# A change to a kernel

A Trainium2 kernel in Tile. Each change is traced through the code before it is run; then its result is given, and at the end why.

## The inputs

From the reference program:

~~~python
D_MODEL = 2048
BATCH = 1
SEQ = 512
DEPTH = 1
N_MIXERS = 4
PLE_DIM = 256
EPS = 1e-6
BLOCK = 128
SWA_HEADS = 32
SWA_KV_HEADS = 4
SWA_HEAD_DIM = 64
SWA_GROUP = SWA_HEADS // SWA_KV_HEADS
SWA_WIDTH = SWA_HEADS * SWA_HEAD_DIM
SWA_KV_WIDTH = SWA_KV_HEADS * SWA_HEAD_DIM
WINDOW = 128
REL_BUCKETS = 32
REL_MAX_DIST = 128
CONV_WIDTH = D_MODEL
CONV_TAPS = 3
SSM_WIDTH = D_MODEL
SSM_GROUP = 16
SSM_STATE = 64
SSM_GROUPS = SSM_WIDTH // SSM_GROUP
DT_MIN = 1e-3
DT_MAX = 1e-1
FOX_HEADS = 32
FOX_HEAD_DIM = 64
FOX_WIDTH = FOX_HEADS * FOX_HEAD_DIM
kernel_name = 'hybrid_swa_conv_s5_fox_trunk'
~~~

The reference program's inputs, by name, type and shape:

~~~text
x: float32 [1, 512, 2048]
p: float32 [1, 1, 512, 256]
norm_g: float32 [1, 2048]
final_g: float32 [2048]
rel_bias: float32 [32, 32]
swa_w_in: float32 [1, 2048, 4608]
swa_w_out: float32 [1, 2048, 2048]
swa_sinks: float32 [1, 32]
conv_w_in: float32 [0, 2048, 8192]
conv_kernel: float32 [0, 3, 2048]
conv_w_out: float32 [0, 2048, 2048]
ssm_w_in: float32 [0, 2048, 4096]
ssm_lam_re: float32 [0, 128, 64]
ssm_lam_im: float32 [0, 128, 64]
ssm_log_dt: float32 [0, 128]
ssm_b_re: float32 [0, 128, 64, 16]
ssm_b_im: float32 [0, 128, 64, 16]
ssm_c_re: float32 [0, 128, 16, 64]
ssm_c_im: float32 [0, 128, 16, 64]
ssm_d: float32 [0, 2048]
ssm_w_glu: float32 [0, 2048, 4096]
ssm_b_glu: float32 [0, 4096]
ssm_w_out: float32 [0, 2048, 2048]
fox_w_in: float32 [0, 2048, 8192]
fox_w_fg: float32 [0, 2048, 32]
fox_b_fg: float32 [0, 32]
fox_w_out: float32 [0, 2048, 2048]
ple_proj: float32 [1, 256, 2048]
ple_norm: float32 [1, 2048]
ple_gate: float32 [1, 2048, 2048]
~~~

## The kernel

This version passes the check below. Parts that the changes do not touch are left out, as marked.

~~~python
from contextlib import ExitStack
from functools import partial as partial_of
import numpy as np
import concourse.bass as bass
import concourse.tile as tile
from concourse import mybir
from concourse.masks import make_identity
from concourse._compat import with_exitstack
F32 = mybir.dt.float32
F32R = mybir.dt.float32r
AF = mybir.ActivationFunctionType
ALU = mybir.AluOpType
AX = mybir.AxisListType
PSUM = bass.MemoryType.PSUM
D = 2048
S = 512
P = 128
KC = D // P
NB = S // P
HEADS = 32
KVH = 4
HD = 64
PAIRS = HEADS // 2
GROUP = HEADS // KVH
HB = P // 2
QB = P // GROUP
STEP = 2 * QB
STEPS = S // STEP
BUCKETS = 32
MAX_DIST = 128
WINDOW = 128
PLE = 256
EPS = 1e-6
MASKED = -3.0e38
TOEP = 384
WARM = 34
PAD = 32
def bucket_of(dist):
    exact = BUCKETS // 2
    d = np.maximum(dist, 1).astype(np.float32)
    large = exact + (
        np.log(d / exact) / np.log(MAX_DIST / exact) * (BUCKETS - exact)
    ).astype(np.int32)
    large = np.minimum(large, BUCKETS - 1)
    return np.where(dist < exact, dist, large).astype(np.int32)
@with_exitstack
def trunk_kernel(ctx: ExitStack, tc: tile.TileContext, a: dict):
    nc = tc.nc
    def pool(name, bufs=1, **kw):
        return ctx.enter_context(tc.tile_pool(name=name, bufs=bufs, **kw))
    ctx.enter_context(tc.manual_schedule(engines={mybir.EngineType.PE, mybir.EngineType.SP}))
    const = pool("const")
    psum = pool("psum", bufs=2, space=PSUM)
    banks_s = ExitStack()
    others = {"s": banks_s.enter_context(tc.tile_pool(name="psum_s", bufs=2, space=PSUM))}
    const.tile([P, PAD], F32, name="pad")
    pn = const.tile([P, KC], F32, name="pn")
    whole = pool("whole", bufs=4)
    wpool = pool("wpool", bufs=3)
    acts = pool("acts", bufs=KC // 2)
    mid = ExitStack()
    more = mid.enter_context(tc.tile_pool(name="more", bufs=KC // 2))
    def quarter(name):
        return whole.tile([P, 4, S], F32, tag="quarter", name=name)
    def bank(name, tag):
        return others.get(tag, psum).tile([P, 512], F32, tag=tag, name=name)
    WE = 1024
    class Weights:
        def __init__(self):
            self.srcs, self.raw, self.made, self.open = [], [], [], []
        def add(self, src):
            self.srcs.append(src)
        def load(self, upto):
            for i in range(len(self.raw), upto):
                self.raw.append(wpool.tile([P, WE], F32, tag="wraw", name=f"wraw{i}"))
                nc.sync.dma_start(self.raw[i], self.srcs[i])
        def high(self):
            i = len(self.made)
            self.load(min(i + 3, len(self.srcs)))
            hi, lo = (wpool.tile([P, WE], F32R, tag=f"w{v}", name=f"w{v}{i}") for v in ("hi", "lo"))
            nc.scalar.copy(hi, self.raw[i])
            self.made.append(tuple(t.rearrange("p (k c) -> p k c", k=8) for t in (hi, lo)))
            self.open.append((lo, self.raw[i], hi))
        def low(self):
            lo, raw, hi = self.open.pop(0)
            nc.vector.tensor_sub(lo, raw, hi.bitcast(F32))
        def split(self):
            self.high()
            self.low()
    W = Weights()
    def mm3(ps, sh, sl, mh, ml, first, last, more=False):
        nc.tensor.matmul(ps, sh, mh, start=first, stop=False, skip_group_check=more)
        nc.tensor.matmul(ps, sh, ml, start=False, stop=False, skip_group_check=more)
        nc.tensor.matmul(ps, sl, mh, start=False, stop=last, skip_group_check=more)
    sinkb = const.tile([P, KVH], F32, name="sinkb")
    ident = const.tile([P, P], F32, name="ident")
    make_identity(nc, ident)
    kvq = mid.enter_context(tc.tile_pool(name="kvq", bufs=1))
    rb = kvq.tile([P, S], F32, name="rb")
    pre = ExitStack()
    start_pool = pre.enter_context(tc.tile_pool(name="start", bufs=3))
    w0s = {0: start_pool.tile([P, 768], F32, tag="w0", name="w0_0")}
    nc.scalar.dma_start(w0s[0][:, 512:], a["w_first"][0][:, 512:])
    warm = const.tile([P, 1], F32, name="warm")
    nc.vector.memset(warm, 1.0)
    nc.scalar.activation(warm, warm, AF.Sqrt)
    ones = nc.const_aps.tensor(1.0, [P, P], mybir.dt.bfloat16)
    warm_ps = bank("warm_ps", "p")
    for _ in range(WARM):
# ... lines 110 to 114 left out
    rstd1 = const.tile([P, NB], F32, name="rstd1")
    ssq1 = const.tile([P, NB], F32, name="ssq1")
    def run(gen):
        for _ in gen:
            pass
    def rsqrt_mean(out, ssq, n, nm):
        w = out.shape[-1]
        ms = const.tile([P, w], F32, name=f"ms_{nm}")
        rt = const.tile([P, w], F32, name=f"rt_{nm}")
        y = const.tile([P, w], F32, name=f"y_{nm}")
        t = const.tile([P, w], F32, name=f"t_{nm}")
# ... lines 126 to 140 left out
    for k in range(KC):
        both = start_pool.tile([P, 2, 768], F32R, tag="w0s", name=f"w0s{k}")
        wh, wl = both[:, 0], both[:, 1]
        xg = start_pool.tile([P, S + 1], F32, tag="xr", name=f"xr{k}")
        nc.sync.dma_start(xg, a["xT"][k * P : (k + 1) * P, :])
        xr, g1 = xg[:, :S], xg[:, S:]
        w0 = w0s[0] if k == 0 else start_pool.tile([P, 768], F32, tag="w0", name=f"w0_{k}")
# ... lines 148 to 151 left out
        h = room.tile([P, S], F32R, tag="ah", name=f"xh{k}")
        l = room.tile([P, S], F32R, tag="al", name=f"xl{k}")
# ... lines 154 to 202 left out
    def evac_q(c, ps):
        kv, u = divmod(c, 4)
        for n in range(2):
            if u == 0:
                raw_q[kv, n] = kvq.tile([P, 4, S // 2], F32, tag="rawq", name=f"rawq{kv}_{n}", bufs=3)
            here = slice(n * (S // 2), (n + 1) * (S // 2))
            nc.vector.tensor_mul(raw_q[kv, n][:, u], ps[:, here], rb[:, here])
    def make_q(n, e, lo):
        kv, b = divmod(n, NB)
        if (e, lo) == (0, False):
            Q[n] = kvq.tile([P, P // QB, GROUP, QB], F32R, tag="q", name=f"q{n}", bufs=2)
        q = Q[n]
        halves = slice(0, 64), slice(64, 128)
        src = raw_q[kv, b // 2][:, :, b % 2 * P : b % 2 * P + P].rearrange("p u (g q) -> p g u q", q=QB)
        at = q.rearrange("p g (u e) q -> p g u e q", e=2)
        if not lo:
            nc.scalar.copy(at[halves[e], :, :, e], src[halves[e]])
        else:
            nc.vector.tensor_sub(at[halves[1 - e], :, :, e], src[halves[e]], at[halves[e], :, :, e].bitcast(F32))
    for c in range(2):
        evac_q(c, q_ps[c])
    kt = [kvq.tile([P, S], F32, name=f"kt{t}") for t in range(2)]
    K = {}
    def scaled_key(t):
        nc.vector.scalar_tensor_tensor(
            out=kt[t], in0=kt_ps[t], scalar=HD ** -0.5, in1=rb, op0=ALU.mult, op1=ALU.mult
        )
    def make_key(h, lo):
        t, e = divmod(h, 2)
        if not lo:
            K[h] = kvq.tile([P, 2, S], F32R, tag="k", name=f"k{h}", bufs=2)
        k = K[h]
        same = slice(64 * e, 64 * e + 64)
        for o in (slice(0, 64), slice(64, 128)):
            if not lo:
                nc.scalar.copy(k[o, 0], kt[t][same])
            else:
                nc.vector.tensor_sub(k[o, 1], kt[t][same], k[same, 0].bitcast(F32))
    heads = lambda v: v.rearrange("p (h d) -> p h d", h=KVH)
    V = [kvq.tile([P, KVH, 2, HD], F32R, name=f"V{t}") for t in range(NB)]
    def split(dst, v):
        nc.scalar.copy(dst[:, :, 0, :], heads(v))
        nc.vector.tensor_sub(dst[:, :, 1, :], heads(v), dst[:, :, 0, :].bitcast(F32))
# ... lines 246 to 264 left out
    for b in range(exact, BUCKETS):
        d = np.nonzero(bk == b)[0]
        if len(d):
            lo, n = P - 1 + int(d.min()), len(d)
            nc.gpsimd.tensor_copy(tvec[:, lo : lo + n], relb[:, b : b + 1].to_broadcast([HEADS, n]))
    tdram = tc.dram_tile([HEADS, TOEP], F32, name="tdram")
    nc.gpsimd.dma_start(tdram, tvec)
    pre.close()
    banks_s.close()
    spsum = mid.enter_context(tc.tile_pool(name="psum_w", bufs=1, space=PSUM))
    apool = mid.enter_context(tc.tile_pool(name="attn", bufs=1, reuse_waits="tile"))
    U, T, PT, O, gates, biases = {}, {}, {}, {}, {}, {}
    DV = apool.tile([P, NB - 1, 2, KVH * 2 * HD], F32R, name="DV")
    diffs = {}
    def make_diff(n):
        if n == 1:
            diffs["all"] = quarter("diffs").rearrange("p k t -> p (k t)")
        w = KVH * HD
        v = values[0] if n == 3 else diffs["all"][:, 3 * S + (n - 1) * w : 3 * S + n * w]
        lower, upper = slice(0, HB), slice(HB, P)
        nc.gpsimd.tensor_sub(v[lower], values[n][lower], values[n - 1][lower])
        nc.gpsimd.tensor_sub(v[upper], values[n - 1][upper], values[n][upper])
        dst = diffs["all"][:, (n - 1) * S : n * S].bitcast(F32R)
        split(dst.rearrange("p (h l d) -> p h l d", h=KVH, l=2), v)
    def spread_diff(n):
        src = diffs["all"][:, (n - 1) * S : n * S]
        for b in range(2):
            for o in range(2):
                nc.sync.dma_start(DV[HB * o : HB * o + HB, n - 1, b].bitcast(F32), src[HB * b : HB * b + HB])
    def first_chores(i):
        if i == 0:
            for n in range(1, NB):
                make_diff(n)
        if 1 <= i < NB:
            split(V[i], values[i])
            spread_diff(i)
    def load_bias(kv):
        biases[kv] = apool.tile([P, P + HB], F32, tag="bias", name=f"bias{kv}", bufs=2)
        for h in range(GROUP):
            src = bass.AP(
                tensor=tdram.tensor, offset=tdram.offset + (GROUP * kv + h) * TOEP + HB, ap=[[1, QB], [1, P + HB]]
            )
            nc.sync.dma_start(biases[kv][QB * h : QB * h + QB], src)
    def where(i):
        kv, j = divmod(i, STEPS)
        g, half = divmod(j, 2)
        return kv, j, g, 2 * half
    def scores(i):
        kv, j, g, s = where(i)
        if j == 8 and kv + 1 < KVH:
            load_bias(kv + 1)
        key = K[kv]
        q = Q[i // 4]
        s_ps = SP[i] = spsum.tile([P, 2, S], F32, tag="w", name=f"s{i}")
        n = (HB, P)[g] if g < 2 else P + QB
        for u in range(2):
            st = q[:, (2 * i + u) % (P // QB)].rearrange("p h q -> p (h q)")
            first = 0 if g < 2 else (g - 2) * HB + (s + u) * QB
            nc.tensor.matmul(s_ps[:, u, : 2 * n], st, key[:, :, first : first + n], start=True, stop=True)
    SP = {}
    def place(i):
# ... lines 326 to 328 left out
        t = T[i] = apool.tile([P, 2, 4 + P + HB], F32, tag="t", name=f"t{i}", bufs=4)
# ... lines 330 to 340 left out
    def views(i):
        t, odd = T[i], where(i)[2] % 2
        return (t[:, :, 65:194], t[:, :, 65:193]) if odd else (t[:, :, 0:129], t[:, :, 1:129])
    def biased(i):
        kv, j, g, s = where(i)
        odd = g % 2
        n = (HB, P)[g] if g < 2 else P + QB
        t, s_ps, bias = T[i], SP.pop(i), biases[kv][:, ::-1]
        seen, pr = views(i)
        if g < 2:
# ... lines 351 to 365 left out
        sm = SM[i] = apool.tile([P, 8], F32, tag="sm", name=f"sm{i}", bufs=4)
        nc.vector.tensor_reduce(sm[:, 0:2], seen, axis=AX.X, op=ALU.max, negate=True)
    SM = {}
    def exps(i):
        seen, sm = views(i)[0], SM[i]
        for u in range(2):
            su = seen[:, u, :]
            nc.scalar.activation(su, su, AF.Exp, bias=sm[:, u : u + 1], accum_out=sm[:, 2 + u : 3 + u])
    def inverse(i):
        nc.vector.reciprocal(SM[i][:, 4:6], SM[i][:, 2:4])
    def shares(i):
        pr, sm = views(i)[1], SM.pop(i)
        for u in range(2):
            nc.scalar.mul(pr[:, u], pr[:, u], sm[:, 4 + u : 5 + u])
    def turn(i):
        pr = views(i)[1]
        T.pop(i)
        pt = PT[i] = bank(f"pt{i}", "t")[:, :256]
        for u in range(2):
            nc.tensor.transpose(pt[:, u * P : (u + 1) * P], pr[:, u, :], ident)
    def high(i):
        r = R[i] = apool.tile([P, 2, 256], F32R, tag="r", name=f"r{i}", bufs=2)
        nc.scalar.copy(r[:, 0], PT[i])
    R = {}
    def low(i):
# ... lines 391 to 394 left out
        if g >= 2:
            own = apool.tile([P, 256], F32R, tag="own", name=f"own{i}", bufs=2)
# ... lines 397 to 407 left out
    def weigh(i):
# ... lines 409 to 411 left out
        if j == 0:
            U[kv] = apool.tile([P, 4, S], F32, tag="u", name=f"u{kv}", bufs=2)
# ... lines 414 to 418 left out
        for low in range(2):
            nc.tensor.matmul(out, first, r[:, low], start=low == 0, stop=own is None and low == 1)
        if own is not None:
            nc.tensor.matmul(
                out, DV[:, n - 1, b, kv * 2 * HD : (kv + 1) * 2 * HD], own, start=False, stop=True
            )
    sides = [(slice(0, 64), slice(64, 128)), (slice(64, 128), slice(0, 64))]
    TMP = {}
    def cross(i):
        kv, j, g, s = where(i)
        if s:
            tmp = TMP[i] = apool.tile([P, 4, 4, QB], F32, tag="tmp", name=f"tmp{i}", bufs=1)
            for e, (o, x) in enumerate(sides):
                nc.scalar.copy(tmp[o], O[kv][x, :, :, e, :])
    def merge(i):
        kv, j, g, s = where(i)
        if s:
            tmp, ops = TMP.pop(i), O[kv]
            dst = U[kv][:, :, g * HB : (g + 1) * HB].rearrange("p u (g q) -> p g u q", q=QB)
            for e, (o, x) in enumerate(sides):
                nc.vector.tensor_add(dst[o], ops[o, :, :, e, :], tmp[o])
        if j == STEPS - 1:
            for c in range(4 * kv, 4 * kv + 4):
                weighed.add(c)
                if c in open_gates:
                    due.append(c)
    weighed, open_gates, due = set(), set(), []
    ah, al = {}, {}
    def gate_value():
        c = due.pop(0)
        src = gates[c // 4][:, c % 4, :]
        nc.vector.scalar_tensor_tensor(
            out=src, in0=src, scalar=0.5, in1=U[c // 4][:, c % 4], op0=ALU.mult, op1=ALU.mult
        )
    def evac_gate(c, ps):
        if c % 4 == 0:
            gates[c // 4] = quarter(f"gate{c // 4}")
        g = gates[c // 4][:, c % 4, :]
        nc.vector.tensor_mul(g, ps, rb)
        nc.scalar.activation(ps, g, AF.Tanh, scale=0.5)
        def rest():
            nc.vector.scalar_tensor_tensor(out=g, in0=ps, scalar=1.0, in1=g, op0=ALU.add, op1=ALU.mult)
            open_gates.add(c)
            if c in weighed:
                due.append(c)
        fill.append((None, rest))
    fill = []
    def blk(t):
        return slice(t * P, (t + 1) * P)
    rooms = []
    ORDER_OUT, ORDER_PLE = (1, 7, 2, 6, 5, 3, 4), (2, 7, 1, 6, 5, 3, 4)
    summed, copies, adds = {}, [], []
    def block(nm, r, c, jj, m):
        return a[nm][2 * (c - 1) + jj, 4 * (r - 1) + m]
    SUMS = [("w_out", 7), ("w_out", 5), ("w_out", 6), ("ple_gate", 7), ("ple_gate", 5)]
    small = {}
    def small_piece(kh, jj, i):
        return block("w_out", 2, 1, jj, 2 * kh + i)
    def small_sum(q, first, more):
        for i in range(2):
            t = small[q, i] = tc.dram_tile([P, WE], F32, name=f"small_{q}_{i}")
            copies.append((t, first(i)))
            adds.append((t, more(i)))
# ... lines 482 to 494 left out
    SUM_STEPS = 2 * len(copies) + 6
    def sum_weights(i):
        if i % 2 == 0 and i // 2 < len(copies):
            nc.sync.dma_start(*copies[i // 2])
        elif i % 2 == 1 and 0 <= i // 2 - 3 < len(adds):
            nc.gpsimd.dma_start(*adds[i // 2 - 3], accum_op=ALU.add, max_dma_last_dim=8192)
    class Pieces:
        def __init__(self):
            self.specs, self.base, self.made, self.grown, self.due = [], {}, {}, {}, []
            self.aside, self.first4, self.last4 = set(), 0, 0
        def add(self, kind, srcs, key=None):
            self.specs.append((kind, srcs, key))
        def _prepare(self, i):
            kind, src, key = self.specs[i]
            if kind == "grow":
                t = self.grown[key]
                nc.gpsimd.dma_start(t, src, accum_op=ALU.add)
            else:
                if kind == "seed":
                    t = self.grown[key] = rooms[0].tile([P, WE], F32, tag="grown", name=f"grown{i}", bufs=8)
                else:
                    t = wpool.tile([P, WE], F32, tag="wraw", name=f"braw{i}")
                nc.sync.dma_start(t.rearrange("p (k c) -> p k c", k=2) if kind == "proj" else t, src)
            self.base[i] = t
        def _split(self, i):
# ... lines 520 to 523 left out
            else:
                hi = wpool.tile([P, WE], F32R, tag="whi", name=f"bhi{i}")
                lo = wpool.tile([P, WE], F32R, tag="wlo", name=f"blo{i}")
# ... lines 527 to 531 left out
        def split_last(self, k, hi, lo):
            i = len(self.specs) - 8 + k
            raw = self.base.pop(i)
            nc.scalar.copy(hi, raw)
            nc.vector.tensor_sub(lo, raw, hi.bitcast(F32))
            self.made[i] = tuple([t[:, :512], t[:, 512:]] for t in (hi, lo))
        done = 0
        def ahead(self, i):
            last = len(self.specs) - 9
            for n in range(max(i, 0), min(i + 6, last) + 1):
                kind = self.specs[n][0]
                if n not in self.base and n >= self.done and kind not in ("grow", "part") and (kind == "seed" or n <= i + (4 if self.first4 <= i < self.last4 - 2 else 3)):
                    self._prepare(n)
            while self.done <= min(i + (3 if self.first4 <= i < self.last4 - 2 else 2), last):
                self._split(self.done)
                self.done += 1
        def get(self, i):
            self.ahead(i)
            kind, _, key = self.specs[i]
            if kind in ("seed", "grow"):
                n = next((n for n in range(i + 1, len(self.specs)) if self.specs[n][2] == key), None)
                if n is not None:
                    self.due.append((i + 6, partial_of(self._prepare, n)))
                elif key[0] == inside.nm:
                    self.due.append((i + GROW, partial_of(inside.grow, key)))
            while self.due and self.due[0][0] <= i:
                self.due.pop(0)[1]()
            return self.made.pop(i)
    B = Pieces()
    GROW = 4
    FOURTH = 14, 68
    FINAL_G = 6
    ORDER_IN = (1, 7, 6, 2, 5, 4, 3)
    class Inside:
        def __init__(self, nm):
            self.nm, self.made = nm, {}
        def grow(self, key):
            nm, jj, m = key
            nc.gpsimd.dma_start(B.grown[key], block(nm, 2, 1, jj, m), accum_op=ALU.add)
        def begin(self):
            s7 = rooms[0].tile([P, 2, 2, 512], F32, tag="partial", name="sum7", bufs=2)
            self.s7 = s7.rearrange("p i k c -> p i (k c)")
            self.t = {(kh, jj, i): B.grown[self.nm, jj, 2 * kh + i] for kh in range(2) for jj in range(2) for i in range(2)}
        def sums(self):
            for i in range(2):
                nc.gpsimd.dma_start(self.s7[:, i], self.t[1, 1, i])
                yield
            for i in range(2):
                self.grow_by(self.s7[:, i], self.t[0, 1, i])
                yield
            for i in range(2):
                self.grow_by(self.t[0, 1, i], self.t[0, 0, i])
                yield
        def grow_by(self, out, more):
            nc.gpsimd.dma_start(out, more, accum_op=ALU.add)
        def raw(self, q, i):
            if q == 7:
                return self.s7[:, i]
            return self.t[{1: (0, 0), 6: (0, 0), 5: (0, 1), 2: (1, 0), 4: (1, 0), 3: (1, 1)}[q] + (i,)]
        def split(self, q, i):
            if q == 1:
                self.grow_by(self.t[0, 0, i], self.s7[:, i])
            elif q == 2:
                self.grow_by(self.t[1, 0, i], self.t[0, 0, i])
        def forms(self):
            v = lambda r, c: gates[2 + c][:, :, 256 + r * P : 256 + (r + 1) * P]
            v11, v12, v21, v22 = v(0, 0), v(0, 1), v(1, 0), v(1, 1)
            for q in ORDER_IN:
# ... lines 600 to 605 left out
                fh = acts.tile([P, 4, P], F32R, tag="ah", name=f"ih{q}")
                fl = acts.tile([P, 4, P], F32R, tag="al", name=f"il{q}")
# ... lines 608 to 640 left out
    SHARED = [(3, 0, 0), (3, 0, 1), "n", (3, 0, 2), "n", "n", (3, 0, 3), "n", (3, 1, 0), "n", "n", (3, 1, 1), "n", "n", (3, 1, 2), (3, 1, 3)]
    SHARED += ["n"] * (14 - SHARED.count("n"))
    OUT = [(p, jj, m) for p in (1, 7) for jj in range(2) for m in range(4)]
# ... lines 644 to 650 left out
    OUT += SHARED
    def add_stage(nm, order):
        at = {}
        if nm == inside.nm:
            parts = [(q, i) for q in ORDER_IN for i in range(2)]
            smalls = [(q, i) for q in ORDER_IN for i in range(2)]
            for step in OUT:
                if step == "m":
                    q, i = smalls.pop(0)
                    raw = {1: (0, 0), 2: (1, 0), 3: (1, 1)}.get(q)
                    B.add("one", small_piece(*raw, i) if raw else small[q, i])
                    continue
                if step == "n":
                    B.add("part", inside, parts.pop(0))
                    continue
                p, jj, m = step
                if (nm, p) in SUMS:
                    src = summed[nm, p, jj, m]
# ... lines 669 to 672 left out
        def add_embeds(p, jj):
            if nm == "ple_gate" and p in (1, 5, 3, 4):
                j = jj + 2 * (p in (5, 3))
                B.add("proj", a["ple_proj"].rearrange("(k p) d -> p k d", p=P)[:, :, j * 512 : (j + 1) * 512])
        for p in order:
            for jj in range(2):
                if nm == "ple_gate" and (p, jj) == (4, 0):
                    for v in range(2):
                        at["e", v] = len(B.specs)
                        add_embeds(p, v)
                at[p, jj] = len(B.specs)
                for m in range(4):
                    if (nm, p) in SUMS:
# ... lines 686 to 696 left out
    class Forms:
        def __init__(self, quarters, nm):
            self.q, self.nm, self.made = quarters, nm, {}
        def steps(self, p):
            self.made[p] = []
            for h in range(2):
                a11, a21 = self.q[h][:, :, :256], self.q[h][:, :, 256:]
                a12, a22 = self.q[2 + h][:, :, :256], self.q[2 + h][:, :, 256:]
                if self.nm == "o":
                    src, sub = {
                        1: (a11, None), 7: (a11, (a21, a11)), 2: (a12, None), 6: (a11, (a22, a11)),
                        5: (a21, (a21, a22)), 3: (a12, (a12, a11)), 4: (a22, None),
                    }[p]
                else:
                    src, sub = {
                        2: (a12, None), 7: (a21, (a21, a11)), 1: (a11, None), 6: (a21, (a22, a21)),
                        5: (a11, (a11, a21)), 3: (a12, (a12, a21)), 4: (a22, None),
                    }[p]
                if sub:
                    nc.vector.tensor_sub(src, *sub)
                    yield
                for n in range(2):
                    v = src[:, 2 * n : 2 * n + 2]
                    fh = acts.tile([P, 2, 256], F32R, tag="ah", name=f"fh{self.nm}{p}_{h}{n}")
                    fl = acts.tile([P, 2, 256], F32R, tag="al", name=f"fl{self.nm}{p}_{h}{n}")
                    if p == 1:
                        nc.scalar.mul(fh, v, -1.0)
                        nc.vector.scalar_tensor_tensor(
                            out=fl, in0=v, scalar=-1.0, in1=fh.bitcast(F32), op0=ALU.mult, op1=ALU.subtract
                        )
                    else:
                        nc.scalar.copy(fh, v)
                        nc.vector.tensor_sub(fl, v, fh.bitcast(F32))
                    self.made[p].append((fh, fl))
                    yield
    out_forms = Forms(gates, "o")
    first_form = out_forms.steps(1)
    def projections():
        for m, (kind, c) in enumerate(kinds):
            ps = bank(f"{kind}ps{c}", "p")
            for k in range(KC):
                if m == len(kinds) - 1 and k % 8 == 0:
                    B.ahead(k // 8 - 2)
                if m == len(kinds) - 1 and k in (2, 5, 12, 14):
                    next(first_form, None)
                wh, wl = W.made[2 * m + k // 8]
                mm3(ps, wh[:, k % 8, :], wl[:, k % 8, :], xh[k], xl[k], k == 0, k == KC - 1)
                if k == KC - 1:
                    if kind == "q":
                        evac_q(c, ps)
                    else:
                        evac_gate(c, ps)
                yield
    proj = projections()
    during = ExitStack()
    during.enter_context(
        tc.manual_schedule(
            engines={getattr(mybir.EngineType, v) for v in ("PE", "SP", "Pool", "DVE", "Activation")}
        )
    )
    load_bias(0)
    blocks = KVH * STEPS
    at = 0
    def ksteps(n):
        nonlocal at
        for _ in range(n):
            while len(W.made) <= min(at // 8, len(W.srcs) - 1):
                W.split()
            at += 1
            next(proj)
    def splits(ahead):
        return len(W.made) <= min(at // 8 + ahead, len(W.srcs) - 1)
    for _ in range(2 * 2):
        while splits(2):
            W.split()
        ksteps(8)
    for e in range(2):
        for lo in (False, True):
            make_q(0, e, lo)
    while splits(2):
        W.split()
    ksteps(6)
    left = KC * len(kinds) - at
    def both(f, *v):
        fill.append((partial_of(f, *v, False), partial_of(f, *v, True)))
    for i in range(blocks + 3):
        if i % 4 in (0, 1) and 4 <= i + 4 - i % 4 < blocks:
            both(make_q, i // 4 + 1, i % 4)
            fill.insert(0, fill.pop())
        if i in (5, 20, 36):
            both(make_key, 1 + i // 16)
        if len(due) > sum(d is gate_value for _, d in fill):
            fill.append((None, gate_value))
        now = fill[:2]
        del fill[:2]
        while W.open:
            W.low()
        if 2 <= i < blocks + 2:
            turn(i - 2)
        if 3 <= i:
            weigh(i - 3)
        if i < blocks:
            scores(i)
            place(i)
        if 2 <= i < blocks + 2:
            high(i - 2)
        if 3 <= i:
            cross(i - 3)
        if 1 <= i < blocks + 1:
            shares(i - 1)
        for act, dve in now:
            if act:
                act()
        if i < blocks:
            biased(i)
        if 2 <= i < blocks + 2:
            low(i - 2)
        if 3 <= i:
            merge(i - 3)
        for act, dve in now:
            dve()
        if i < blocks:
            exps(i)
            first_chores(i)
        if splits(2):
            W.high()
        if i < blocks:
            inverse(i)
        todo = left // (blocks + 2 - i) if i < blocks + 2 else 0
        left -= todo
        ksteps(todo)
        if i < blocks:
            for n in range(i * SUM_STEPS // blocks, (i + 1) * SUM_STEPS // blocks):
                sum_weights(n)
    while W.open:
        W.low()
    for _ in proj:
        pass
    while fill:
        fill.pop(0)[1]()
    while due:
        gate_value()
    during.close()
    mid.close()
    others["s"] = pool("psum_s2", space=PSUM, bufs=2, reuse_waits="tile")
    late = pool("late", reuse_waits="tile")
    rooms.append(late)
    spare = late.tile([P, 2 * WE], F32R, name="spare")
    rooms.append(spare)
    B.first4, B.last4 = FOURTH
    x1 = [late.tile([P, NB, 512], F32, name=f"x1_{j}") for j in range(4)]
    fg = late.tile([P, D], F32, name="fg")
    pTh = late.tile([P, 2, S], F32R, name="pTh")
    pTl = late.tile([P, 2, S], F32R, name="pTl")
    ssq2 = const.tile([P, NB, 4], F32, name="ssq2")
    ssq3 = const.tile([P, NB, 5], F32, name="ssq3")
    chain = {}
    def banks(p, jj, nm):
        if p in (6, 5, 3):
            return chain[jj]
        tag = ("to" if p == 7 or (nm, p) == ("o", 2) else "sp")[jj]
        ps = [bank(f"{nm}{p}_{jj}_{tb}", tag) for tb in range(2)]
        if p == 1:
            chain[jj] = ps
        return ps
    later = []
    def some_later(parts):
        for _ in range(-(-len(later) // parts)):
            later.pop(0)()
    def unit(p, jj, at, forms, todo):
        ps = banks(p, jj, forms.nm)
        f = forms.made[p]
        first = p not in (6, 5, 3)
        for m in range(4):
            bh, bl = B.get(at[p, jj] + m)
            for kk in range(2):
                k = 2 * m + kk
                fh, fl = f[m]
                for tb in range(2):
                    mm3(ps[tb], fh[:, kk, blk(tb)], fl[:, kk, blk(tb)], bh[kk], bl[kk], first and k == 0, k == 7, not first)
            some_later(4 - m)
            todo()
        return ps
    def load_x(j):
        nc.sync.dma_start(x1[j][:, :2], a["x"].rearrange("(t p) d -> p t d", p=P)[:, :2, j * 512 : (j + 1) * 512])
    def add_x(j):
        nc.gpsimd.dma_start(
            x1[j][:, 2:], a["x"].rearrange("(t p) d -> p t d", p=P)[:, 2:, j * 512 : (j + 1) * 512], accum_op=ALU.add
        )
    def partial(nm):
        return late.tile([P, 2, 2, 512], F32, tag="partial", name=nm, bufs=2)
    def squares(t, j):
        junk = late.tile([P, 512], F32, tag="junk", name=f"junk{j}_{t}", bufs=3)
        nc.scalar.activation(junk, x1[j][:, t, :], AF.Square, accum_out=ssq2[:, t, j : j + 1])
    hT = {}
    VECTOR_TURNS = {(6, 0), (7, 0)}
    def turn(kp, th, tag):
        g = kp // 2
        if g not in hT:
            hT[g] = quarter(f"hT{g}")
        tp = bank(f"tp{kp}_{th}", tag)
        for n in range(2):
            k = 2 * kp + n
            for tb in range(2):
                src = x1[k // 4][:, 2 * th + tb, (k % 4) * P : (k % 4 + 1) * P]
                nc.tensor.transpose(tp[:, (2 * n + tb) * P : (2 * n + tb + 1) * P], src, ident)
        for n in range(2):
            k = 2 * kp + n
            out, src = hT[g][:, k % 4, th * 256 : th * 256 + 256], tp[:, n * 256 : n * 256 + 256]
            if (kp, th) in VECTOR_TURNS:
                nc.vector.tensor_scalar_mul(out, src, pn[:, k : k + 1])
            else:
                nc.scalar.mul(out, src, pn[:, k : k + 1])
    ple_forms = Forms(hT, "g")
    ple_first = ple_forms.steps(2)
    def add_y(p, jj, tb, ps):
        c11, c12, c21, c22 = ((2 * v + jj, 2 * u + tb) for u in range(2) for v in range(2))
        whither = {
            1: [(c11, -1)], 2: [(c11, 1)], 7: [(c22, 1), (c21, -1)], 6: [(c21, -1)], 5: [(c22, 1)], 3: [(c12, 1)],
            4: [(c21, 1)],
        }[p]
        for (j, t), sign in whither:
            xt = x1[j][:, t, :]
            if p == 7:
                nc.scalar.mul(xt, ps, float(sign))
            elif sign > 0:
                nc.vector.tensor_add(xt, ps, xt)
            else:
                nc.vector.tensor_sub(xt, xt, ps)
            if p in (5, 3):
                squares(t, j)
    turns = []
    def part(p, jj):
        ps = banks(p, jj, "o")
        f = out_forms.made[p]
        first = p not in (6, 5, 3)
        for m in range(4):
            fh, fl = f[m]
            bh, bl = B.get(at)
            for kk in range(2):
                k = 2 * m + kk
                for tb in range(2):
                    mm3(ps[tb], fh[:, kk, blk(tb)], fl[:, kk, blk(tb)], bh[kk], bl[kk], first and k == 0, k == 7, not first)
            if m == 3:
                posts = [partial_of(add_y, p, jj, tb, ps[tb]) for tb in range(2)]
                if p == 1:
                    held[p, jj] = posts
                else:
                    coming.extend(posts)
            yield
    def inner_part(p, forms, tags):
        x = None
        for q in ORDER_IN:
            if q in (1, 7, 2, 4):
                ps = bank(f"o{p}_{q}", tags[q])
                x = ps if q == 1 else x
            else:
                ps = x
            for i in range(2):
                bh, bl = B.get(at)
                fh, fl = forms[q]
                for kk in range(2):
                    k = 2 * i + kk
                    mm3(ps, fh[:, k], fl[:, k], bh[kk], bl[kk], q in (1, 7, 2, 4) and k == 0, k == 3, q in (6, 5, 3))
                if i == 1:
                    coming.append(partial_of(add_in, p, q, ps))
                yield
    def add_in(p, q, ps):
        whither = {
            1: [((0, 0), -1)], 2: [((0, 0), 1)], 7: [((1, 1), 1), ((1, 0), -1)], 6: [((1, 0), -1)],
            5: [((1, 1), 1)], 3: [((0, 1), 1)], 4: [((1, 0), 1)],
        }[q]
        for (r, c), sign in whither:
            j, t = c, (2 if p == 4 else 0) + r
            xt = x1[j][:, t, :]
            if sign > 0:
                nc.vector.tensor_add(xt, ps, xt)
            else:
                nc.vector.tensor_sub(xt, xt, ps)
            if q in (2, 5, 3, 4):
                squares(t, j)
    def turns_of(*v):
        for kp, th, tag in v:
            turn(kp, th, tag)
    x_at = {(1, 1, 2): 0, (7, 0, 2): 1, (6, 1, 1): 2, (6, 1, 3): 3}
    waiting = {(7, 0): (1, 0), (6, 0): (1, 1)}
    small_made = {}
    smalls = small_forms(small_made)
    seeds = [n for n, spec in enumerate(B.specs) if spec[0] == "seed" and spec[2][0] == inside.nm]
    sooner = {(p, jj, m): 4 * (p == 7) + 2 * jj + m // 2 for p in (1, 7) for jj in range(2) for m in (1, 3)}
    held, coming = {}, []
    inner_sums, inner_forms = inside.sums(), inside.forms()
    extra = {
        (5, 1, 0): [inside.begin, inner_sums, inner_sums], (5, 1, 1): [inner_forms, inner_sums, inner_sums],
        (5, 1, 2): [inner_forms, inner_sums, inner_sums], (5, 1, 3): [inner_forms], (3, 0, 0): [inner_forms],
        (3, 0, 1): [partial_of(turn, 0, 0, "o")],
        (3, 0, 3): [partial_of(turn, 1, 0, "o")],
        (3, 1, 0): [partial_of(turn, 2, 0, "o")],
        (3, 1, 1): [inner_forms, partial_of(turn, 3, 0, "o")], (3, 1, 2): [inner_forms], (3, 1, 3): [inner_forms],
        7: [partial_of(turn, 4, 0, "s")], 8: [partial_of(turn, 5, 0, "s"), ple_first],
        9: [partial_of(turn, 4, 1, "o"), ple_first], 10: [partial_of(turn, 6, 0, "p"), partial_of(turn, 7, 0, "p")],
        11: [partial_of(turn, 5, 1, "o"), ple_first],
        12: [partial_of(turn, 6, 1, "o"), ple_first], 13: [partial_of(turn, 7, 1, "o")],
    }
    extra[7, 0, 2] = extra[7, 1, 0] = [smalls]
    extra[6, 0, 0] = [partial_of(add_x, 0), partial_of(add_x, 1)]
    extra[6, 0, 1] = [partial_of(add_x, 2), partial_of(add_x, 3)]
    made, inner, seen = {}, inner_part(4, inside.made, {1: "t", 4: "t", 7: "o", 2: "o"}), 0
    inner2, seen2 = inner_part(2, small_made, {1: "t", 7: "t", 2: "o", 4: "o"}), 0
    ahead = {p: out_forms.steps(n) for p, n in zip((1, 7, 6, 5), (7, 6, 5, 3))}
    for at, step in enumerate(OUT):
        if step == "n":
            next(inner)
            step, p = seen, None
            seen += 1
        elif step == "m":
            next(inner2)
            step, p = ("m", seen2), None
            seen2 += 1
            if seen2 % 2 == 0:
                next(smalls, None)
        else:
            p, jj, m = step
            if m == 0:
                made[p, jj] = part(p, jj)
                later.extend(held.pop(waiting.get((p, jj)), ()))
            next(made[p, jj], None)
        for _ in range(-(-len(later) // 2)):
            later.pop(0)()
        later.extend(coming)
        coming.clear()
        if step in x_at:
            load_x(x_at[step])
        if step in sooner:
            B._prepare(seeds[sooner[step]])
        if p in ahead and (p != 5 or seen2 >= 10):
            next(ahead[p], None)
            if (jj, m) == (1, 3):
                run(ahead[p])
        for f in extra.get(step, ()):
            next(f, None) if hasattr(f, "send") else f()
        if step == FINAL_G:
            nc.sync.dma_start(fg, a["final_g"].partition_broadcast(P))
    turns = []
    run(ple_first)
    assert not turns
    rstd2 = const.tile([P, NB], F32, name="rstd2")
    ss2 = const.tile([P, NB], F32, name="ss2")
    pT = wpool.tile([P, WE], F32, tag="wraw", name="pT").rearrange("p (k t) -> p k t", k=2)
    nc.sync.dma_start(pT, a["pT"])
    nc.scalar.copy(pTh, pT)
    nc.vector.tensor_sub(pTl, pT, pTh.bitcast(F32))
    done = {t: 0 for t in range(NB)}
    def embed(t, w, tag, c=slice(0, 512)):
        e_ps = bank(f"e{t}_{done[t]}", tag)
        for k in range(2):
            mm3(e_ps[:, c], pTh[:, k, blk(t)], pTl[:, k, blk(t)], w[0][k][:, c], w[1][k][:, c], k == 0, k == 1)
        return e_ps
    def gated(t, j, zin, z, e_ps, c=slice(0, 512)):
        n = done[t]
        done[t] += 1
        xt = x1[j][:, t, c]
        nc.scalar.activation(z, zin, AF.Sigmoid, scale=rstd2[:, t : t + 1])
        yield
        nc.vector.tensor_mul(z, e_ps[:, c], z)
        nc.vector.tensor_add(xt, xt, z)
        yield
        if (t, j) != (3, 1):
            nc.scalar.activation(z, xt, AF.Square, accum_out=ssq3[:, t, n : n + 1])
        else:
            nc.vector.scalar_tensor_tensor(
                out=z, in0=xt, scalar=1.0, in1=xt, op0=ALU.mult, op1=ALU.mult, accum_out=ssq3[:, t, n : n + 1]
            )
    def gain(j):
        return fg[:, j * 512 : (j + 1) * 512]
    def by_gain(t, j):
        nc.vector.tensor_mul(x1[j][:, t, :], x1[j][:, t, :], gain(j))
    def store(t, j, queue=nc.sync):
        queue.dma_start(a["out"][t * P : (t + 1) * P, j * 512 : (j + 1) * 512], x1[j][:, t, :])
    def row(t, j, yn):
        xt = x1[j][:, t, :]
        nc.vector.scalar_tensor_tensor(out=xt, in0=xt, scalar=yn, in1=gain(j), op0=ALU.mult, op1=ALU.mult)
    def written():
        ctx.enter_context(
            tc.manual_schedule(
                engines={getattr(mybir.EngineType, v) for v in ("PE", "SP", "DVE", "Activation", "Pool")}
            )
        )
    s2, s7 = partial("s2"), partial("s7")
    turns = [(kp, 1) for kp in range(4)]
    def gate(p, jj, ps, e):
        zs = []
        for tb in range(2):
            v2, v7 = s2[:, jj, tb], s7[:, jj, tb]
            if p == 2:
                nc.scalar.copy(v2, ps[tb])
            elif p == 7:
                nc.scalar.copy(v7, ps[tb])
            elif p == 1:
                nc.vector.tensor_sub(v2, v2, ps[tb])
                zs.append((tb, jj, v2, v2))
            elif p == 6:
                nc.vector.tensor_add(v2, ps[tb], v7)
            elif p == 5:
                nc.vector.tensor_add(v7, ps[tb], v7)
                zs.append((2 + tb, 2 + jj, v7, v7))
            else:
                zs.append((tb, 2 + jj, ps[tb], late.tile([P, 512], F32, tag="junk", name=f"z{jj}_{tb}", bufs=3)))
        return [gated(*z, e[z[0]]) for z in zs]
    def gate_later(*v):
        zs = gate(*v)
        if zs:
            z, y = zs
            later[:0] = [lambda: (next(z), next(y)), lambda: next(z), lambda: next(y), lambda: (run(z), run(y))]
    rooms4 = {}
    early = {(6, 1, 2): 0, (5, 0, 2): 1, (5, 0, 3): 2, (5, 1, 2): 3, (5, 1, 3): 4, (3, 0, 3): 5, (3, 1, 2): 6}
    def split_last(k):
        if k == 0:
            B.split_last(k, spare[:, :WE], spare[:, WE:])
            return
        if k % 2:
            rooms4[(k - 1) // 2] = quarter(f"last{k}").rearrange("p k t -> p (k t)").bitcast(F32R)
        lo = late.tile([P, WE], F32R, tag="grown", name=f"low{k}", bufs=8)
        B.split_last(k, rooms4[(k - 1) // 2][:, (k - 1) % 2 * WE : ((k - 1) % 2 + 1) * WE], lo)
    for n, p in enumerate(ORDER_PLE[:-1]):
        nxt = ple_forms.steps(ORDER_PLE[n + 1])
        if n == 1:
            written()
        for jj in range(2):
            calls = iter(range(4))
            def todo():
                k = early.get((p, jj, next(calls)))
                if turns:
                    turn(*turns.pop(0), "t")
                    if not turns:
                        nc.vector.tensor_reduce(ss2, ssq2, axis=AX.X, op=ALU.add)
                        run(rsqrt_mean(rstd2, ss2, D, "r2"))
                    return
                next(nxt, None)
                if p == 2:
                    next(nxt, None)
                if k is not None:
                    split_last(k)
            ps = unit(p, jj, at_ple, ple_forms, todo)
            e = {}
            if p in (1, 5, 3):
                w = B.get(at_ple[p, jj] + 4)
                for t in (0, 1) if p in (1, 3) else (2, 3):
                    e[t] = embed(t, w, "to"[jj])
            if (p, jj) != (3, 1):
                later.insert(0, partial_of(gate_later, p, jj, ps, e))
        run(nxt)
    while later:
        later.pop(0)()
    w = [B.get(at_ple["e", jj]) for jj in range(2)]
    f = ple_forms.made[4]
    def block(jj, tb, tag, e_tag, c=slice(0, 512), less=None):
        ps = bank(f"last{jj}_{tb}_{c.start}", tag)
        for n, v in enumerate(less or ()):
            nc.tensor.matmul(ps[:, c], minus, v, start=n == 0, stop=False)
        for k in range(8):
            fh, fl = f[k // 2]
            bh, bl = B.made[at_ple[4, jj] + k // 2]
            mm3(ps[:, c], fh[:, k % 2, blk(tb)], fl[:, k % 2, blk(tb)], bh[k % 2][:, c], bl[k % 2][:, c], k == 0 and not less, k == 7)
        e_ps = embed(2 + tb, w[jj], e_tag, c)
        z = s2[:, jj, tb, c]
        def opened():
            if less:
                return gated(2 + tb, jj, ps[:, c], z, e_ps, c)
            nc.vector.tensor_sub(z, ps[:, c], z)
            return gated(2 + tb, jj, z, z, e_ps, c)
        return opened
    two = gate(3, 1, ps, e)
    for g in two:
        next(g)
    minus = late.tile([P, P], F32R, name="minus")
    less = [late.tile([P, 256], F32R, name=f"less{n}") for n in range(2)]
    nc.scalar.mul(minus, ident, -1.0)
    nc.scalar.copy(less[0], s2[:, 1, 1, 256:])
    nc.vector.tensor_sub(less[1], s2[:, 1, 1, 256:], less[0].bitcast(F32))
    for g in two:
        next(g)
    split_last(7)
    for g in two:
        run(g)
    yn2 = const.tile([P, 3], F32, name="yn2")
    ssum = const.tile([P, 3], F32, name="ssum")
    nc.vector.tensor_reduce(ssum[:, :2], ssq3[:, :2, :4], axis=AX.X, op=ALU.add)
    root = rsqrt_mean(yn2[:, :2], ssum[:, :2], D, "r3")
    next(root)
    g = block(0, 0, "s", "o")()
    run(root)
    next(g)
    for j in range(4):
        row(0, j, yn2[:, 0:1])
        store(0, j)
    next(g)
    run(g)
    for j in range(4):
        row(1, j, yn2[:, 1:2])
        store(1, j)
    g = block(1, 0, "s", "t")()
    next(g)
    for j in (2, 3):
        by_gain(2, j)
    next(g)
    run(g)
    for j in (2, 3):
        by_gain(3, j)
    nc.vector.tensor_reduce(ssum[:, 2:], ssq3[:, 2, :4], axis=AX.X, op=ALU.add)
    root = rsqrt_mean(yn2[:, 2:], ssum[:, 2:], D, "r4")
    next(root)
    g = block(0, 1, "p", "o")()
    run(root)
    next(g)
    for j in range(2):
        row(2, j, yn2[:, 2:])
        store(2, j)
    for j in (2, 3):
        nc.scalar.mul(x1[j][:, 2, :], x1[j][:, 2, :], yn2[:, 2:])
        store(2, j)
    next(g)
    run(g)
    base, ms, rt, im, ys, nw, yn = (const.tile([P, 1], F32, name=f"{v}_3") for v in ("base", "ms", "rt", "im", "ys", "nw", "yn"))
    g = block(1, 1, "p", "t", slice(0, 256))()
    next(g)
    by_gain(3, 0)
    next(g)
    run(g)
    n = done[3]
    nc.vector.tensor_reduce(base, ssq3[:, 3, :n], axis=AX.X, op=ALU.add)
    nc.vector.tensor_scalar(base, base, 1.0 / D, EPS, op0=ALU.mult, op1=ALU.add)
    nc.vector.tensor_mul(x1[1][:, 3, :256], x1[1][:, 3, :256], gain(1)[:, :256])
    last = block(1, 1, "s", "o", slice(256, 512), less)()
    n += 1
    next(last)
    next(last)
    run(last)
    lastsq = ssq3[:, 3, n - 1 : n]
    nc.scalar.activation(rt, lastsq, AF.Sqrt, scale=1.0 / D, bias=base)
    nc.vector.scalar_tensor_tensor(out=ms, in0=lastsq, scalar=1.0 / D, in1=base, op0=ALU.mult, op1=ALU.add)
    nc.vector.reciprocal(im, ms)
    nc.scalar.mul(ys, rt, im)
    nc.vector.scalar_tensor_tensor(out=nw, in0=rt, scalar=im, in1=rt, op0=ALU.mult, op1=ALU.mult)
    nc.vector.tensor_scalar(nw, nw, -0.5, 1.5, op0=ALU.mult, op1=ALU.add)
    nc.scalar.mul(yn, ys, nw)
    def scaled(out, x):
        nc.vector.tensor_scalar(out, x, ys, nw, op0=ALU.mult, op1=ALU.mult)
# ... lines 1245 to 1260 left out
    tiles = lambda v: f(v.reshape(KC, P, -1, P).transpose(2, 1, 0, 3).reshape(-1, P, KC * P))
# ... lines 1262 to 1285 left out
def kernel(**inputs):
# ... lines 1287 to 1290 left out
    for name, v in laid_out(inputs).items():
        arrays[f"in_{name}"] = v
        aps[name] = nc.dram_tensor(f"in_{name}", v.shape, mybir.dt.from_np(v.dtype), kind="ExternalInput").ap()
    aps["out"] = nc.dram_tensor("out_0", (S, D), F32, kind="ExternalOutput").ap()
    with tile.TileContext(nc) as tc, tc.manual_schedule(engines={mybir.EngineType.PE}):
        trunk_kernel(tc, aps)
    r = _run(nc, [arrays], core_ids=[0])
    return r.results[0]["out_0"].reshape(1, S, D)
~~~

## The check

Each version is built for the chip and then run in the instruction-level simulator with its race detector on. The run must end, and the outputs must be finite and agree with the reference within bounds. A version can fail by a data race, a semaphore race, a deadlock, NaN or inf, wrong values, a read of memory that it has not written, or a refusal by the build. The simulator fills memory that was never written with NaN and refuses most reads of bytes that still belong to an earlier tile. Tile gives a tile its slot at its first write; tiles of one tag take their slots in the order in which the code first writes them, while other ready work may be reordered; a deadlock over slots is found when the kernel is built.

## Change 1, to the kernel above

~~~diff
--- before.py
+++ after.py
@@ -925,7 +925,6 @@
                 nc.vector.tensor_sub(xt, xt, ps)
             if p in (5, 3):
                 squares(t, j)
-    turns = []
     def part(p, jj):
         ps = banks(p, jj, "o")
         f = out_forms.made[p]
@@ -1001,6 +1000,12 @@
     extra[7, 0, 2] = extra[7, 1, 0] = [smalls]
     extra[6, 0, 0] = [partial_of(add_x, 0), partial_of(add_x, 1)]
     extra[6, 0, 1] = [partial_of(add_x, 2), partial_of(add_x, 3)]
+    order = ExitStack()
+    order.enter_context(
+        tc.manual_schedule(
+            engines={getattr(mybir.EngineType, v) for v in ("PE", "SP", "Pool", "DVE", "Activation")}
+        )
+    )
     made, inner, seen = {}, inner_part(4, inside.made, {1: "t", 4: "t", 7: "o", 2: "o"}), 0
     inner2, seen2 = inner_part(2, small_made, {1: "t", 7: "t", 2: "o", 4: "o"}), 0
     ahead = {p: out_forms.steps(n) for p, n in zip((1, 7, 6, 5), (7, 6, 5, 3))}
@@ -1037,9 +1042,8 @@
             next(f, None) if hasattr(f, "send") else f()
         if step == FINAL_G:
             nc.sync.dma_start(fg, a["final_g"].partition_broadcast(P))
-    turns = []
     run(ple_first)
-    assert not turns
+    order.close()
     rstd2 = const.tile([P, NB], F32, name="rstd2")
     ss2 = const.tile([P, NB], F32, name="ss2")
     pT = wpool.tile([P, WE], F32, tag="wraw", name="pT").rearrange("p (k t) -> p k t", k=2)
~~~

### Trace

1. The diff, hunk by hunk.
 - Hunk 1 drops `turns = []` before `part`. It touches a Python name only.
 - Hunk 2 opens `order` with `manual_schedule` for PE, SP, Pool, DVE and Activation, just before the `for at, step in enumerate(OUT)` loop. No buffer, shape, tag or index changes. The ACT, DVE and Pool queues are now held to code order there; PE and SP already were.
 - Hunk 3 drops a second `turns = []` and the assert, and puts `order.close()` after `run(ple_first)`.

2. Is `turns` read before it is assigned? `todo` tests `if turns:`, and `turns = [(kp, 1) for kp in range(4)]` stands before the unit loop. `turns_of` iterates its own arguments. That assignment closes the point.

3. What can the new order break? Data dependencies still run from earlier code to later code. The only edge that can point forward is a slot: a tile's first write waits until an older tile of the tag has had its last access. If that access stands later in code on a held engine, a cycle can form. So each tag written inside the loop needs a look.

4. Weights `whi`/`wlo`, 3 slots. `get(i)` splits up to i+2, or i+3 in the 14 to 68 range. Tile i+2 takes the slot of i-1, whose matmuls stand earlier. The fourth place in the range belongs to `_split`, partly left out; nothing is concluded from it.

5. Tag `ah`/`al`, 8 slots. At (7,0,0) `ahead[7]` starts the forms of 6, while those of 1 had their last matmul at (1,1,3) if the left-out part of `OUT` keeps that order. The `m` steps and `small_forms` are partly unseen, so the tag stays open here.

6. Tag `quarter`, `whole` with `bufs=4`. There are sixteen gate columns, `gates[c // 4]`, so gates 0 to 3 fill all four slots (`diffs` ended earlier). In the loop, `turn` makes `hT[g] = quarter(...)`, g = kp // 2.
 - kp 0 at (3,0,1) writes hT[0]. `gates[0]` and `gates[1]` are last touched by `steps(3)` (`3: (a12, (a12, a11))`), completed by `run(ahead[p])` at (5,1,3). Two slots are free in time.
 - kp 2 at (3,1,0) writes hT[1], taking the second.
 - kp 4 at key 7 writes hT[2]. It needs the slot of `gates[2]` or `gates[3]`.

7. Where is key 7? `SHARED` holds all 14 `n` steps, matching the 14 `parts`, so none lies in the unseen part of `OUT`. Counting from 0: n0 after (3,0,1), n1 and n2 after (3,0,2), n3 after (3,0,3), n4 and n5 after (3,1,0), n6 and n7 after (3,1,1). Then come (3,1,2) and (3,1,3). Since `step, p = seen, None` precedes `seen += 1`, key 7 is n7, before (3,1,2).

8. Who still reads `gates[2]` and `gates[3]` at n7? `forms` takes `v = lambda r, c: gates[2 + c][:, :, 256 + r * P : ...]`. `inner_forms` is advanced at (5,1,1), (5,1,2), (5,1,3), (3,0,0), (3,1,1), (3,1,2) and (3,1,3): seven calls for the seven entries of `ORDER_IN`. After (3,1,1) five have run, leaving 4 and 3. The form bodies are partly left out. By the pattern of `Forms`, 4 is a22 (in `gates[3]`) and 3 is a12 minus a11 (in `gates[3]` and `gates[2]`). Both gates would thus be live past n7.

9. Does the queue jam? At n7 `turn(4, 0, "s")` ends in `nc.scalar.mul(out, src, pn[...])`; (4,0) is not in `VECTOR_TURNS`, so ACT makes the first write of hT[2]. ACT waits for a gate slot. The ACT copy for form 4 stands behind it. Could DVE alone release `gates[2]` by the subtraction of form 3? Ahead of it in DVE code order stand `lo` subtractions, such as that of form 4, which need ACT's `hi` first. ACT's queue is strict FIFO, as the Trainium skill states for ScalarE. So ACT waits for DVE, and DVE for ACT.

10. Why did the former version escape? ACT and DVE were free, so later form work could go ahead of the waiting `mul`, and PE only carried the transposes into bank `s`. This freedom is what hunk 2 takes away.

11. Remaining: PSUM banks. `turn` reads its bank in the same call, and `later` posts come a step or two after their matmuls. PE order is unchanged. No race arises, since the dependencies Tile tracks are kept.

12. Weighing: the cycle over `quarter` is met on every schedule that keeps code order, at n7. It rests on the printed step order and four slots; the only unseen piece is the body of `forms`, whose call count fits seven forms. A slot cycle is found at build. The forecast is a deadlock.

Verdict before the run: it deadlocks (chance of passing: 6 in 100).

### Result

The version deadlocked.

~~~text
DeadlockException: Deadlock detected!
Tile hT2_6147 (needed by I-6153, InstActivation from kernel.py::909) is waiting for a slot of tag 'quarter' of pool 'whole' (bufs=4); all of that tag's slots are held by gate2_3998, gate3_4587, hT0_5948, hT1_6062.
Tile pT_6339 (needed by I-6340, InstDMACopy from kernel.py::1050) is waiting for a slot of tag 'wraw' of pool 'wpool' (bufs=3); all of that tag's slots are held by braw68_6246, braw69_6274, braw70_6317.
If the tiles on a line above must be live at the same time, raise bufs= for their tag or give some of them another tag.
  line 1299, in kernel: with tile.TileContext(nc) as tc, tc.manual_schedule(engines={mybir.EngineType.PE}):
~~~

## Trying a fix

Steps 6 to 9 found this: hT2 is refused a quarter slot while gate2, gate3, hT0 and hT1 hold all four. pT's wait behind braw68 to braw70 follows from the jam. A repair can put turn 4 behind the last inner_forms call; (3, 1, 3) does, before turn 5.

~~~diff
--- before.py
+++ after.py
@@ -992,6 +992,6 @@
         (3, 0, 3): [partial_of(turn, 1, 0, "o")],
         (3, 1, 0): [partial_of(turn, 2, 0, "o")],
-        (3, 1, 1): [inner_forms, partial_of(turn, 3, 0, "o")], (3, 1, 2): [inner_forms], (3, 1, 3): [inner_forms],
-        7: [partial_of(turn, 4, 0, "s")], 8: [partial_of(turn, 5, 0, "s"), ple_first],
+        (3, 1, 1): [inner_forms, partial_of(turn, 3, 0, "o")], (3, 1, 2): [inner_forms],
+        (3, 1, 3): [inner_forms, partial_of(turn, 4, 0, "s")], 8: [partial_of(turn, 5, 0, "s"), ple_first],
         9: [partial_of(turn, 4, 1, "o"), ple_first], 10: [partial_of(turn, 6, 0, "p"), partial_of(turn, 7, 0, "p")],
         11: [partial_of(turn, 5, 1, "o"), ple_first],
~~~

The seventh form is made before the first write of hT2, so both gates likely end earlier in code, and hT3 at key 10 is the fourth quarter tile. The s banks of product (3, 0) are evacuated by then, and ple_first still reads hT2 at key 8. The new risk is small; the left-out bodies of forms and _split could hide another reader or a second cycle in the steps after key 7. Chance of passing: 85 in 100.

The patched version passed the check.

The run confirms that placing the hT2 write after the seventh `inner_forms` call lets the build finish, and the check passed; the patched version was not run on a chip. It cures the fault by order and keeps the added schedule. It gives up the turn's earlier place at key 7. The head of key 8, before turn 5, would also stand behind that call, but no run tried it. The left-out form bodies stayed a guess.

## Why change 1 failed

The rule that decides the case: a tile's first write waits for the last use of the slot it needs, and that use must not itself have to come after the waiting write, through the code order of a held engine or through work that it waits for. It comes from the stated build rules and the message. Before change 1, Activation and DVE were not held in this loop, so later form work could go first.

On a chip. The build stops while the instructions are being ordered, so no program exists and nothing reaches a chip.

The trace in hindsight. Steps 6 to 8 decided it: hT2 at key 7, five of seven form calls run by then, gates 2 and 3 live. Step 9's loop between ACT and DVE rested on the left-out body of `forms`; the message names only the waiting Activation, so that detail stays likely, though the patched version passed once the turn stood behind the last call. Step 5 left `ah`/`al` open; the message lists no wait on either, and the patched version passed. The trace did not foresee the `wraw` wait. Two side remarks are off, and neither bears on the forecast. Step 4's range ends before 66, since the test is `self.first4 <= i < self.last4 - 2`. Step 11's "a step or two" does not hold for the posts of 1, which `held` keeps until (7,0) and (6,0).

To carry over. When a change holds more engines to code order, look for each tag at the last uses of the slot a new tile needs, counting generator calls step by step. A use that stands before the tile's first write in code is safe; one that stands after it jams the build when it must come after that write, in the same held queue or through work that waits for it.
